# A change to a kernel

A Trainium2 kernel in raw Bass. Each change is traced through the code before it is run; then its result is given, and at the end why.

## The inputs

From the reference program:

~~~python
D_MODEL = 1024
BATCH = 1
SEQ = 512
DEPTH = 1
HEAD_DIM = 64
NORM_EPS = 1e-6
RWKV_HEADS = 8
RWKV_WIDTH = RWKV_HEADS * HEAD_DIM
LORA_DECAY = 64
LORA_AAA = 64
LORA_GATE = 128
RWKV_COLS = 3 * RWKV_WIDTH + LORA_DECAY + LORA_AAA + LORA_GATE
RWKV_SPLITS = (RWKV_WIDTH, 2 * RWKV_WIDTH, 3 * RWKV_WIDTH,
               3 * RWKV_WIDTH + LORA_DECAY, 3 * RWKV_WIDTH + LORA_DECAY + LORA_AAA)
RWKV_GN_EPS = 64e-5
CONV_WIDTH = 512
CONV_K = 3
CONV_COLS = 3 * CONV_WIDTH
ATTN_GROUPS = ((128, 1), (512, 4), (2048, 16))
HEADS_PER_GROUP = 4
ATTN_HEADS = HEADS_PER_GROUP * len(ATTN_GROUPS)
ATTN_WIDTH = ATTN_HEADS * HEAD_DIM
ATTN_COLS = 3 * ATTN_WIDTH
ATTN_OUT_WIDTH = HEADS_PER_GROUP * HEAD_DIM
ALIBI_MAX_EXP = 8.0
N_BRANCH = 3
GATE_COLS = N_BRANCH * D_MODEL
IN_COLS = RWKV_COLS + CONV_COLS + ATTN_COLS + GATE_COLS
IN_SPLITS = (RWKV_COLS, RWKV_COLS + CONV_COLS, RWKV_COLS + CONV_COLS + ATTN_COLS)
D_FF = ((8 * D_MODEL + 767) // 768) * 256
~~~

The reference program's inputs, by name, type and shape:

~~~text
x: float32 [1, 512, 1024]
norm_mix_pre: float32 [1, 1024]
norm_mix_post: float32 [1, 1024]
norm_ffn_pre: float32 [1, 1024]
norm_ffn_post: float32 [1, 1024]
w_in: float32 [1, 1024, 8704]
rwkv_mu: float32 [1, 1792]
rwkv_w0: float32 [1, 512]
rwkv_w_up: float32 [1, 64, 512]
rwkv_a0: float32 [1, 512]
rwkv_a_up: float32 [1, 64, 512]
rwkv_g_up: float32 [1, 128, 512]
rwkv_k_k: float32 [1, 512]
rwkv_k_a: float32 [1, 512]
rwkv_r_k: float32 [1, 8, 64]
rwkv_ln_w: float32 [1, 512]
rwkv_ln_b: float32 [1, 512]
conv_w: float32 [1, 3, 512]
w_branch: float32 [1, 1280, 1024]
w_out: float32 [1, 1024, 1024]
w_ffn_in: float32 [1, 1024, 5632]
w_ffn_out: float32 [1, 2816, 1024]
~~~

## The kernel

This version passes the check below. Parts that the changes do not touch are left out, as marked.

~~~python
import math
from contextlib import ExitStack
import concourse.bass as bass
from concourse import mybir
def hybrid_layer(nc, x, norm_mix_pre, norm_mix_post, norm_ffn_pre, norm_ffn_post, w_in, rwkv_mu,
                 rwkv_w0, rwkv_w_up, rwkv_a0, rwkv_a_up, rwkv_g_up, rwkv_k_k, rwkv_k_a, rwkv_r_k,
                 rwkv_ln_w, rwkv_ln_b, conv_w, w_branch, w_out, w_ffn_in, w_ffn_out, out, spill):
    F = mybir.dt.float32
    R = mybir.dt.float32r
    I32 = mybir.dt.int32
    ALU = mybir.AluOpType
    ACT = mybir.ActivationFunctionType
    AX = mybir.AxisListType.X
    P = 128
    SEQ, D = x.shape[1], x.shape[2]
    NT = SEQ // P
    KT = D // P
    HD = 64
    NH = rwkv_r_k.shape[1]
    RW = NH * HD
    NJ = RW // P
    CW = conv_w.shape[2]
    CJ = CW // P
# ... lines 24 to 30 left out
    RT = rwkv_mu.shape[1] // P
    GATE0 = w_in.shape[2] - 3 * D
    PROJ_T = GATE0 // P
    CONV_T = 0
# ... lines 35 to 41 left out
    PITCH = SEQ + PAD
# ... lines 43 to 54 left out
    S_FIN = S_OUT + N_OUT
    S_FOUT = S_FIN + N_FIN
    N_SLOTS = S_FOUT + N_FOUT
    C_MU = 0
    C_W0 = C_MU + RT
    C_A0 = C_W0 + NJ
    C_KK = C_A0 + NJ
# ... lines 62 to 69 left out
    with ExitStack() as ctx:
        top = [(nc.sbuf_base + 63) // 64 * 64]
        def size(shape):
            return (4 * math.prod(shape[1:]) + 31) // 32 * 32
        def fixed(name, shape, dt=F):
            t = nc.alloc_sbuf_tensor_at(name, shape, dt, offset=top[0])
            top[0] += size(shape)
            return t
        w_raw = fixed("w_raw", [P, 2, SLOT])
        w_hi = fixed("w_hi", [P, 2, SLOT], R)
        w_lo = fixed("w_lo", [P, 2, SLOT], R)
        a_hi = fixed("a_hi", [P, KT, SEQ], R)
# ... lines 82 to 87 stand in the diff
        head_ones = fixed("head_ones", [P, P])
        lora_up = fixed("lora_up", [P, RW])
        g_up = fixed("g_up", [P, RW])
        params = fixed("params", [P, 68])
        stat = fixed("stat", [P, 64])
        small = fixed("small", [P, 128])
        ARENA = top[0]
        def arena(name, shape, offset, dt=F):
            assert ARENA + offset + size(shape) <= nc.sbuf_usable_end, (name, offset)
            return nc.alloc_sbuf_tensor_at(name, shape, dt, offset=ARENA + offset), offset + size(shape)
# ... lines 98 to 104 left out
        AT_C = up32((RT + CJ) * PITCH * 4)
        AT_Q = up32(ATT_T * PITCH * 4)
        y_c, AT_TAIL = arena("y_c", [P, 2, SEQ], AT_YC)
        param_rows, _ = arena("param_rows", [64, P], AT_TAIL + 5 * 4 * SEQ + 4096)
        PITCH4 = 4 * PITCH
        qk_sorted, o = arena("qk_sorted", [P, 2, 4, SEQ], AT_C)
# ... lines 111 to 118 left out
        weights, o = arena("weights", [P, NG, SEQ], AT_ROWS)
        top_row, o = arena("top_row", [P, SEQ], o)
        p_buf, o = arena("p_buf", [P, 2, 2 * SEQ], up32((CONV_T + CJ) * PITCH4))
        pt_buf, o = arena("pt_buf", [P, 2, 2 * SEQ - P], o)
        assert o <= 3 * CJ * PITCH4
        o_win, o = arena("o_win", [P, 2, SEQ], up32((ATT_T + 2) * PITCH4))
        den, o = arena("den", [P, 2, SEQ], o)
        assert o <= (ATT_T + AJ) * PITCH4
        o_dil, o = arena("o_dil", [P, NG - 1, 2, SEQ], up32((ATT_T + AJ + 2) * PITCH4))
# ... lines 128 to 134 stand in the diff
        wt, _ = arena("wt", [P, NH, P], o)
        cum, o = arena("cum", [P, NJ, P], e)
        tt, _ = arena("tt", [P, NH, P], e)
        prev, o = arena("prev", [P, NJ, P], o)
        ep, o = arena("ep", [P, NJ, P], o)
        kk, e = arena("kk", [P, NJ, P], o)
        qb, _ = arena("qb", [P, NH, HD], o)
# ... lines 142 to 161 stand in the diff
        merged, o = arena("merged", [P, KT, SEQ], o)
        g_att, _ = arena("g_att", [P, KT, SEQ], up32((CONV_T + CJ) * PITCH4))
        g_ab, o = arena("g_ab", [P, 2, 2, 2, SEQ], o)
        tmp, o = arena("tmp", [P, 2, SEQ], o)
        x_in, o = arena("x_in", [P, NT, D], AT_C)
        gain_mix, o = arena("gain_mix", [P, D], o)
        f_hi, o = arena("f_hi", [P, FT, SEQ], 0, R)
        f_lo, o = arena("f_lo", [P, FT, SEQ], o, R)
        x1, o = arena("x1", [P, NT, D], o)
# ... lines 171 to 173 left out
        squares, _ = arena("squares", [P, D], o)
# ... lines 175 to 177 left out
        ps = ctx.enter_context(nc.psum_tensor("ps", [P, 8, SEQ], F))
        class Signal:
            def __init__(self, name, per=1):
                self.sem, self.per = ctx.enter_context(nc.semaphore(name)), per
            def at(self, turn=0, k=0):
                return turn * self.per + k + 1
# ... lines 184 to 186 left out
        hi_ready, lo_ready, slot_used = sem("hi_ready"), sem("lo_ready"), sem("slot_used")
# ... lines 188 to 195 left out
        dve_chain, act_chain, pool_chain = sem("dve_chain"), sem("act_chain"), sem("pool_chain")
        consts_ready, params_ready, rows_turned = sem("consts_ready"), sem("params_ready"), sem("rows_turned")
# ... lines 198 to 200 left out
        proj_out = sem("proj_out")
        v_turned, v_ready = sem("v_turned"), sem("v_ready")
        scores_done, scores_max, probs_ready = sem("scores_done"), sem("scores_max"), sem("probs_ready")
        probs_turned, probs_t_ready, pv_done = sem("probs_turned"), sem("probs_t_ready"), sem("pv_done")
        sorted_ready, o_ready, stats_turned = sem("sorted_ready"), sem("o_ready"), sem("stats_turned")
        mix_max, mix_exp, mix_den, spread = sem("mix_max"), sem("mix_exp"), sem("mix_den"), sem("spread")
        y_c_ready = sem("y_c_ready")
        xm_ready, lora_ready, z_done, g_done = Signal("xm_ready"), Signal("lora_ready"), Signal("z_done"), Signal("g_done")
        z_ready, sig_ready, sums_run, exps_ready = Signal("z_ready"), Signal("sig_ready"), Signal("sums_run"), Signal("exps_ready")
# ... lines 210 to 216 stand in the diff
        w_done, w_ready = Signal("w_done"), Signal("w_ready")
        x_done, x_ready = Signal("x_done", 2), Signal("x_ready", 2)
        u_done, u_ready = Signal("u_done", 2), Signal("u_ready", 2)
        s_done, s_ready = Signal("s_done", 2), Signal("s_ready", 2)
        y_done, y_mid, y_sq, y_var = Signal("y_done"), Signal("y_mid"), Signal("y_sq"), Signal("y_var")
        y_std, y_ready, y_turned, y_a_ready = Signal("y_std"), Signal("y_ready"), Signal("y_turned"), Signal("y_a_ready")
        state_zero = sem("state_zero")
        y_hi_ready, y_lo_ready = sem("y_hi_ready"), sem("y_lo_ready")
        att_tile_done = sem("att_tile_done")
# ... lines 226 to 233 left out
        def q_row(gi, hh, which):
            rows, j = slice(HD * (hh % 2), HD * (hh % 2) + HD), hh // 2
            if gi == 0:
                return proj[rows, ATT_T + which * AJ + j, PAD:PAD + SEQ]
            return qk_sorted[rows, which, 2 * (gi - 1) + j]
        def sort_tokens(ap):
            return ap.rearrange("p (i r) -> p r i", r=STRIDE)
        def unsort(ap):
            return ap.rearrange("p (r i) -> p i r", r=STRIDE)
        def by_group(gi, ap):
            return ap if gi == 0 else unsort(ap)
        def token_blocks(ap):
# ... lines 246 to 251 stand in the diff
        def blocks(gi):
            if gi == 0:
                return [(n, k) for n in range(NT) for k in range(max(0, n - 1), n + 1)]
            return [(r, r) for r in range(NT)]
        PART_ORDER = [*range(2 * NJ, BT), *range(2 * NJ)]
        top_of = lambda gi, t=slice(0, NT): small[:, 0:NG * NT * HG].rearrange("p (g t h) -> p g t h", g=NG, t=NT)[:, gi, t]
        sum_of = lambda gi, t=slice(0, NT): stat[:, 0:NG * NT * HG].rearrange("p (g t h) -> p g t h", g=NG, t=NT)[:, gi, t]
        less_top = lambda u: small[:, 48 + NT * (u % 2):48 + NT * (u % 2) + NT]
        class Chain:
            def __init__(self, eng, s):
                self.eng, self.sem, self.base, self.k, self.per, self.turn = eng, s, 0, 0, 0, 0
            def link(self, ins):
                self.k += 1
                ins.then_inc(self.sem, 1)
                self.eng.wait_ge(self.sem, self.turn * self.per + self.base + self.k)
# ... lines 267 to 270 left out
            def end(self, turns):
# ... lines 272 to 279 left out
        def _(sp):
# ... lines 281 to 283 left out
            wf = w_ffn_in[0].rearrange("(k p) (half n c) -> half n p k c", p=P, c=P, half=2)
            wd = w_ffn_out[0].rearrange("(n k p) c -> n p k c", p=P, k=2)
            def load(n, parts):
# ... lines 287 to 289 left out
                for dst, src in parts:
                    sp.dma_start(dst, src).then_inc(raw_loaded[b], 16)
# ... lines 292 to 343 left out
            sp.dma_start(gain_mix[:], norm_mix_post.broadcast_to((P, D))).then_inc(gains_loaded, 16)
            sp.dma_start(gain_ffn[:], norm_ffn_post.broadcast_to((P, D))).then_inc(gain_ffn_loaded, 16)
            wf2 = w_ffn_in[0].rearrange("(k p) (half n two c) -> n two half p k c", p=P, c=P, half=2, two=2)
            with sp.Fori(0, N_FIN // 2, 1) as i:
                for b in range(2):
                    par.b = (S_FIN + b) % 2
                    dst = w_raw[:, par.b].rearrange("p (k half c) -> p k half c", k=KT, half=2)
                    load(i * 2 + (S_FIN + b), [(dst[:, :, 0], wf2[i, b, 0]), (dst[:, :, 1], wf2[i, b, 1])])
# ... lines 352 to 362 left out
        def _(pool):
# ... lines 364 to 367 left out
            link(g.memset(causal[:], 1.0))
# ... lines 369 to 373 left out
            for half in range(2):
                rows = slice(HD * half, HD * half + HD)
                link(g.memset(head_ones[rows, rows], 1.0))
            link(g.memset(chunk_run[:].rearrange("p (n c) -> p n c", c=HD)[:, :, 0:1], 0.0))
            for inclusive in range(2):
                link(g.affine_select(out=causal[:, inclusive], in_=causal[:, inclusive], compare_op=ALU.is_gt,
                                fill=0.0, base=inclusive, pattern=[[1, P]], channel_multiplier=-1))
            for lv in range(LEVELS):
                b = 1 << lv
                nb = HD // b
                m = level_mask[:, lv].rearrange("p (n b) -> p n b", b=b)
                link(g.affine_select(out=m, in_=m, compare_op=ALU.is_ge, fill=0.0, base=-b,
                                pattern=[[-2 * b, nb], [0, b]], channel_multiplier=1))
            for lv in range(LEVELS):
                b = 1 << lv
                nb = HD // b
# ... lines 390 to 396 stand in the diff
            with pool.Fori(0, S_REST // 2 + 1, 1) as i:
                for b in range(2):
                    low(i * 2 + b, b)
            pool.wait_ge(y_a_ready.sem, NT)
            g.iota(dist_i[:], [[-1, 2 * P]], base=P, channel_multiplier=1).then_inc(dist_ready, 1)
            link(g.memset(head_rows[:], 1.0))
            link(g.affine_select(out=head_rows[:], in_=head_rows[:], compare_op=ALU.is_ge, fill=0.0, base=0,
                                 pattern=[[1, 2 * P]], channel_multiplier=-HD))
            g.affine_select(out=head_rows[:], in_=head_rows[:], compare_op=ALU.is_ge, fill=0.0, base=HD - 1,
# ... lines 406 to 410 left out
        def _(act):
# ... lines 412 to 414 left out
            def high(n, loaded, b):
# ... lines 416 to 418 left out
                s.copy(w_hi[:, b], w_raw[:, b]).then_inc(hi_ready, 1)
            def root_mean_square(src, junk, c, done):
                link(s.activation(junk, src, ACT.Square, accum_out=stat[:, c:c + 1]))
# ... lines 422 to 429 left out
            def normed(turn, src, dst, f32, junk, ready, ahead):
                lag = 1 if turn else 0
                for i in range(NT + 2):
                    ahead(i)
                    j = i - lag
                    if 0 <= j < NT:
                        ready(j)
                        root_mean_square(src[:, j], junk, S_X + j, root_ready)
                    if turn == 1 and 0 <= j < NT:
                        act.wait_ge(rstd_ready, j + 1)
                        s.activation(dst[:, j], src[:, j], ACT.Copy, scale=stat[:, S_X + j:S_X + j + 1]).then_inc(h_ready, 1)
                    if i >= 2:
                        c = slice((i - 2) * P, (i - 1) * P)
                        act.wait_ge(scaled, turn * NT + i - 1)
                        s.copy(a_hi[:, :, c], f32[:, :, c]).then_inc(a_hi_ready, 1)
            rows = [(rwkv_mu[0], RT, C_MU), (rwkv_w0[0], NJ, C_W0), (rwkv_a0[0], NJ, C_A0), (rwkv_k_k[0], NJ, C_KK),
                    (rwkv_k_a[0], NJ, C_KA), (norm_mix_pre[0], KT, C_PRE), (norm_ffn_pre[0], KT, C_FPRE)]
            for src, n, c in rows:
                act.dma_start(param_rows[c:c + n, :], src.rearrange("(a b) -> a b", b=P)).then_inc(rows_loaded, 16)
# ... lines 449 to 459 left out
            act.dma_start(ln_wb[:, 0], rwkv_ln_w.broadcast_to((P, RW))).then_inc(ln_loaded, 16)
            act.dma_start(ln_wb[:, 1], rwkv_ln_b.broadcast_to((P, RW))).then_inc(ln_loaded, 16)
# ... lines 462 to 464 left out
            def rwkv(T):
                def need(sig_, k=0):
                    act.wait_ge(sig_.sem, sig_.at(T, k))
                def evacuate(q):
                    k, half = q // 2, q % 2
                    b = k % 2
                    if half == 0:
# ... lines 472 to 476 left out
                    s.copy(spill_buf[:, b, half], ps[:, 6 + half]).then_inc(spill_copied, 1)
                    if half == 1:
# ... lines 479 to 483 left out
                s.activation(xm[0:HD, RT - 2], xm[0:HD, RT - 2], ACT.Tanh)
                s.activation(xm[:, RT - 1], xm[:, RT - 1], ACT.Sigmoid).then_inc(lora_ready.sem, 1)
                need(kk_ready)
                s.activation(sq[:], kk[:], ACT.Square).then_inc(sq_ready.sem, 1)
                evacuate(0)
                need(z_ready)
                s.activation(sig[:], sig[:], ACT.Sigmoid).then_inc(sig_ready.sem, 1)
                need(g_done)
                s.copy(g_tok[:], ps[:, 2].rearrange("p (h c) -> p h c", h=NH)).then_inc(g_ready.sem, 1)
                evacuate(1)
                need(sums_run)
                s.activation(ep[:], cum[:], ACT.Exp, scale=-DECAY)
                s.activation(prev[:], prev[:], ACT.Exp, scale=-DECAY)
                s.activation(cum[:], cum[:], ACT.Exp, scale=DECAY).then_inc(exps_ready.sem, 1)
                evacuate(2)
                need(ssq_ready)
                s.activation(sq[:], sq[:], ACT.Sqrt).then_inc(norm_ready.sem, 1)
# ... lines 501 to 519 stand in the diff
                s.activation(y2[:], y1[:], ACT.Square).then_inc(y_sq.sem, 1)
                evacuate(9)
                need(y_var)
                s.activation(small[:, 48:48 + NH], small[:, 48:48 + NH], ACT.Sqrt).then_inc(y_std.sem, 1)
                evacuate(10)
                evacuate(11)
                need(y_turned)
                dst = y_a[:].rearrange("p j (t c) -> p j t c", c=P)
                s.copy(dst[:, :, T], ps[:, 0].rearrange("p (j c) -> p j c", j=NJ)).then_inc(y_a_ready.sem, 1)
            act.wait_ge(state_zero, 1)
            passes(act, rwkv, NT)
            left = spill[2 * NT * PER_T:].rearrange("(n two) p s -> n p two s", two=2)
            def keep(m, bank):
# ... lines 533 to 535 left out
                s.copy(spill_buf[:, b], ps[:, bank:bank + 2]).then_inc(spill_copied, 2)
# ... lines 537 to 541 left out
            def sort_heads(which):
                if which == 0:
                    act.wait_ge(qkv_loaded, 16)
                for j in range(4):
                    s.copy(qk_sorted[:, which, j].rearrange("p (r i) -> p r i", r=STRIDE),
                           sort_tokens(cols(ATT_T + which * AJ + 2 + j)[:, 0])).then_inc(sorted_ready, 1)
            n_units = len(ATT_UNITS)
            for u in range(n_units + 1):
                if u < n_units:
                    gi, hh = ATT_UNITS[u]
                    act.wait_ge(scores_max, u + 1)
                    for t in range(NT):
                        if gi == 0:
                            c = slice(2 * P * t + (P if t == 0 else 0), 2 * P * (t + 1))
                        else:
                            c = slice(P * t, P * (t + 1))
# ... lines 558 to 562 left out
                if u > 0:
# ... lines 564 to 567 left out
                    if ATT_UNITS[w][0] == 0:
                        s.copy(pt_buf[:, w % 2], ps[:, 4:6].rearrange("p a b -> p (a b)")[:, 0:2 * SEQ - P]).then_inc(probs_t_ready, 1)
                    else:
                        s.copy(pt_buf[:, w % 2, 0:SEQ], ps[:, 4 + w % 2]).then_inc(probs_t_ready, 1)
# ... lines 572 to 577 left out
            for t in PART_ORDER:
                if t >= 2 * NJ:
                    act.wait_ge(y_c_ready, t - 2 * NJ + 1)
                s.copy(y_hi[:, t], y_part(t)).then_inc(y_hi_ready, 1)
# ... lines 582 to 589 left out
            for g in range(N_MERGE):
                high(S_MERGE + g + 2, raw_value(S_MERGE + g + 2), (S_MERGE + g) % 2)
                act.wait_ge(pair_merged, g + 1)
                s.copy(a_hi[:, 2 * g:2 * g + 2], merged[:, 2 * g:2 * g + 2]).then_inc(merged_ready, 1)
# ... lines 594 to 600 left out
            def ffn_in(i):
                for b in range(2):
# ... lines 603 to 608 left out
                    dst = f_hi[:].rearrange("p (n two) t -> p n two t", two=2)
                    s.copy(dst[:, i, b], f_act[:]).then_inc(f_hi_ready, 1)
# ... lines 611 to 622 left out
        def _(dve):
# ... lines 624 to 630 left out
            def add_normed(t, turn, xin, gain, dst, done):
# ... lines 632 to 634 left out
                v.tensor_tensor(dst[:, t], xin[:, t], row[:], ALU.add).then_inc(done, 1)
                dve.wait_ge(done, t + 1)
            def normed(turn, c_gain, f32, base, ahead):
                lag = 1 if turn else 0
                for i in range(NT + 2):
# ... lines 640 to 646 left out
                    if i >= 2:
                        c = slice((i - 2) * P, (i - 1) * P)
                        dve.wait_ge(a_hi_ready, turn * NT + i - 1)
                        v.tensor_tensor(a_lo[:, :, c], f32[:, :, c], a_hi[:, :, c].bitcast(F), ALU.subtract).then_inc(a_lo_ready, 1)
                    if 1 <= i <= NT:
                        t = i - 1
                        dve.wait_ge(turned, turn * NT + t + 1)
                        v.tensor_tensor(f32[:, :, t * P:(t + 1) * P],
                                        ps[:, 2 * t:2 * t + 2].rearrange("p a (b c) -> p (a b) c", c=P),
                                        over(params[:, c_gain:c_gain + KT], (P, KT, P)), ALU.mult).then_inc(scaled, 1)
            v.memset(stat[:, S_EPS:S_EPS + 1], NORM_EPS).then_inc(eps_ready, 1)
            dve.wait_ge(rows_turned, 1)
            link(v.tensor_copy(params[:, 0:N_ROWS], ps[:, 7, 0:N_ROWS]))
            v.tensor_scalar(params[:, C_OMKA:C_OMKA + NJ], params[:, C_KA:C_KA + NJ], -1.0, 1.0, ALU.mult, ALU.add).then_inc(params_ready, 1)
            normed(0, C_PRE, h_f32, 0, lambda i: None)
            dve.wait_ge(a_lo_ready, NT)
            link(v.memset(proj[:, 0:RT, 0:PAD], 0.0))
            for n in range(N_RWKV):
                dve.wait_ge(slot_used, n + 1)
# ... lines 666 to 671 stand in the diff
            def rwkv(T):
                def need(sig_, k=0):
                    dve.wait_ge(sig_.sem, sig_.at(T, k))
                r_, k_, v_ = xm[:, 0:NJ], xm[:, NJ:2 * NJ], xm[:, 2 * NJ:3 * NJ]
                four = (P, NJ, P)
                def par(c, n=NJ):
                    return over(params[:, c:c + n], (P, n, P))
                now = proj[:, 0:RT, PAD:PITCH].rearrange("p j (t c) -> p j t c", c=P)[:, :, T]
                before = proj[:, 0:RT, PAD - 1:PITCH - 1].rearrange("p j (t c) -> p j t c", c=P)[:, :, T]
                link(v.tensor_tensor(xm[:], before, now, ALU.subtract))
                link(v.tensor_tensor(xm[:], xm[:], par(C_MU, RT), ALU.mult))
                v.tensor_tensor(xm[:], xm[:], now, ALU.add).then_inc(xm_ready.sem, 1)
                need(xm_ready)
                v.tensor_tensor(kk[:], k_, par(C_KK), ALU.mult).then_inc(kk_ready.sem, 1)
                need(z_done)
                v.tensor_tensor(sig[:, 0], ps[:, 0].rearrange("p (j t) -> p j t", j=NJ), par(C_W0), ALU.add)
                v.tensor_tensor(sig[:, 1], ps[:, 1].rearrange("p (j t) -> p j t", j=NJ), par(C_A0), ALU.add).then_inc(z_ready.sem, 1)
                need(ssq_done)
                need(sq_ready)
                v.tensor_scalar(sq[:], ps[:, 3].rearrange("p (j t) -> p j t", j=NJ), 1e-12, None, ALU.max).then_inc(ssq_ready.sem, 1)
                need(sig_ready)
                link(v.tensor_tensor_scan(cum[:].rearrange("p j t -> p (j t)"), chunk_run[:],
                                          sig[:, 0].rearrange("p j t -> p (j t)"), 0.0, ALU.mult, ALU.add))
                v.tensor_tensor(prev[:], cum[:], sig[:, 0], ALU.subtract).then_inc(sums_run.sem, 1)
                link(v.tensor_tensor(k2[:], sig[:, 1], par(C_KA), ALU.mult))
                link(v.tensor_tensor(k2[:], k2[:], par(C_OMKA), ALU.add))
                link(v.tensor_tensor(k2[:], k2[:], k_, ALU.mult))
                link(v.tensor_tensor(rk[:], r_, k2[:], ALU.mult))
                link(v.tensor_tensor(rk[:], rk[:], par(C_RK), ALU.mult))
# ... lines 701 to 711 stand in the diff
                                    ends[:, c].broadcast_to((P, NJ, 2)),
                                    head_ones[:, ::HD].unsqueeze(1).broadcast_to((P, NJ, 2)), ALU.mult)
                v.scalar_tensor_tensor(out=ar[:, :, 0], in0=kk[:], scalar=-1.0, in1=prev[:], op0=ALU.mult,
# ... lines 715 to 729 stand in the diff
                    else:
                        need(q_done, lv - 1)
                        src = ps[:, 0].rearrange("p (h c) -> p h c", h=NH)
                    v.tensor_tensor(qb[:], src, level_mask[:, lv].unsqueeze(1).broadcast_to((P, NH, HD)),
                                    ALU.mult).then_inc(q_ready.sem, 1)
                    dst = first_half[lv](tt[:])
                    if lv == 0:
                        need(q_ready, 0)
                        add = qb[:].rearrange("p h (n b) -> p h n b", b=1)
                    else:
                        need(t_done, lv - 1)
                        add = ps[:, 1].rearrange("p (h n b) -> p h n b", h=NH, b=1 << lv)
                    hn = "p h n b -> p (h n) b"
                    v.tensor_tensor(dst.rearrange(hn), dst.rearrange(hn), add.rearrange(hn), ALU.add).then_inc(t_ready.sem, 1)
                    if lv < LEVELS - 1:
                        need(t_ready, lv)
                        v.transpose(wt[:], tt[:]).then_inc(tt_turned.sem, 1)
                for c in range(2):
                    need(s_done, c)
                    link(v.tensor_tensor(state[:], state[:], ps[:, 2].rearrange("p (j h v) -> p j h v", j=NJ, h=2), ALU.add))
                    st = state[:].rearrange("p j h v -> p (j h) v")
                    v.tensor_tensor(st, st, over(small[:, 64 + 8 * c:72 + 8 * c], (P, NH, HD)), ALU.mult).then_inc(s_ready.sem, 1)
                need(y_done)
                y_ps = ps[:, 5].rearrange("p (h v) -> p h v", h=NH)
                full = (P, NH, HD)
                link(v.tensor_reduce(small[:, 40:40 + NH], y_ps, AX, ALU.add))
                link(v.tensor_scalar(small[:, 40:40 + NH], small[:, 40:40 + NH], 1.0 / HD, None, ALU.mult))
                v.tensor_tensor(y1[:], y_ps, over(small[:, 40:40 + NH], full), ALU.subtract).then_inc(y_mid.sem, 1)
# ... lines 758 to 764 stand in the diff
                lnw = [ln_wb[:, k].rearrange("p (h v) -> p h v", h=NH) for k in range(2)]
                link(v.tensor_tensor(y1[:], y1[:], lnw[0], ALU.mult))
                link(v.tensor_tensor(y1[:], y1[:], lnw[1], ALU.add))
                link(v.tensor_tensor(y1[:], y1[:], y2[:], ALU.add))
                need(g_ready)
                v.tensor_tensor(y1[:], y1[:], g_tok[:], ALU.mult).then_inc(y_ready.sem, 1)
                need(y_ready)
            ch.loop(25)
            def rwkv_pass(T):
# ... lines 774 to 776 left out
            ch.end(NT)
# ... lines 778 to 825 left out
            for u, (gi, hh) in enumerate(ATT_UNITS):
# ... lines 827 to 831 left out
                if gi == 0:
# ... lines 833 to 836 left out
                    link(v.scalar_tensor_tensor(out=pb[:, 1:NT], in0=sc[:, 1:NT], scalar=HD ** -0.5,
                                                in1=bias_win[:, hh].unsqueeze(1).broadcast_to((P, NT - 1, 2 * P)),
# ... lines 839 to 841 left out
                else:
                    pb = p_buf[:, u % 2, 0:SEQ].rearrange("p (n c) -> p n c", c=P)
                    link(v.scalar_tensor_tensor(out=pb, in0=ps[:, sb].rearrange("p (n c) -> p n c", c=P), scalar=HD ** -0.5,
                                                in1=bias_dil[:, (gi - 1) * HG + hh].unsqueeze(1).broadcast_to((P, NT, P)),
# ... lines 846 to 852 left out
            row4 = slice(0, HG)
# ... lines 854 to 879 left out
            for i, t in enumerate(PART_ORDER):
# ... lines 881 to 890 left out
            for g in range(N_MERGE):
                dve.wait_ge(slot_used, S_MERGE + g + 1)
                dve.wait_ge(g_ab_ready, g + 1)
                pair = merged[:, 2 * g:2 * g + 2]
                for br in range(2):
                    b0 = 4 * (g % 2) + 2 * br
                    link(v.tensor_tensor(tmp[:], ps[:, b0:b0 + 2], g_ab[:, g % 2, br], ALU.mult))
                    last = v.tensor_tensor(pair, pair, tmp[:], ALU.add)
# ... lines 899 to 902 left out
                v.tensor_tensor(a_lo[:, 2 * g:2 * g + 2], pair, a_hi[:, 2 * g:2 * g + 2].bitcast(F), ALU.subtract).then_inc(a_lo_ready, 1)
# ... lines 904 to 906 left out
            def ffn_in(i):
                for b in range(2):
                    n = i * 2 + b
                    bank = (S_FIN + b) % 2 * 2
                    dve.wait_ge(silu_sig, n + 1)
                    link(v.tensor_tensor(f_act[:], f_sig[:], ps[:, bank], ALU.mult))
                    v.tensor_tensor(f_act[:], f_act[:], ps[:, bank + 1], ALU.mult).then_inc(f_act_ready, 1)
# ... lines 914 to 923 left out
            ch.end(N_FIN // 2)
# ... lines 925 to 928 left out
        def _(pe):
            t_ = nc.tensor
            def three(dst, w0, w1, a0, a1, first, last):
                t_.matmul(dst, w0, a0, start=first, stop=False)
                t_.matmul(dst, w0, a1, start=False, stop=False)
                return t_.matmul(dst, w1, a0, start=False, stop=last)
            def by_channel(b, bank, ahi, alo, col_tiles=2):
                wh = w_hi[:, b].rearrange("p (k c) -> p k c", k=KT)
                wl = w_lo[:, b].rearrange("p (k c) -> p k c", k=KT)
                for m in range(col_tiles):
                    c = slice(m * P, (m + 1) * P)
                    for k in range(KT):
                        last = three(ps[:, bank + m], wh[:, k, c], wl[:, k, c], ahi[:, k], alo[:, k], k == 0, k == KT - 1)
                return last
            def by_token(b, ahi, alo, first, final, order=range(NT), before=lambda t: None):
                wh = w_hi[:, b].rearrange("p (k c) -> p k c", k=2)
                wl = w_lo[:, b].rearrange("p (k c) -> p k c", k=2)
                for t in order:
                    before(t)
                    s_ = slice(t * P, (t + 1) * P)
                    for k in range(2):
                        for half in range(2):
                            c = slice(half * SEQ, (half + 1) * SEQ)
                            last = three(ps[:, 2 * t + half], ahi(k)[:, s_], alo(k)[:, s_], wh[:, k, c], wl[:, k, c],
# ... lines 953 to 956 left out
            pe.wait_ge(consts_ready, 1)
            pe.wait_ge(rows_loaded, 16 * 9)
            t_.transpose(ps[:, 7, 0:N_ROWS], param_rows[0:N_ROWS, :], ident[0:N_ROWS, 0:N_ROWS]).then_inc(rows_turned, 1)
            def turn_rows(src, turn):
                for t in range(NT):
                    pe.wait_ge(h_ready, turn * NT + t + 1)
                    for k in range(KT):
                        last = t_.transpose(ps[:, 2 * t + k // 4, k % 4 * P:(k % 4 + 1) * P], src[:, t, k * P:(k + 1) * P], ident[:])
# ... lines 965 to 984 left out
            def rwkv(T):
                def need(sig_, k=0):
                    pe.wait_ge(sig_.sem, sig_.at(T, k))
                def heads(t, h):
                    r = slice(HD * (h % 2), HD * (h % 2) + HD)
                    return t[r, h // 2]
                units = iter(range(2 * PER_T * KT))
                def fill(count):
                    for _ in range(count):
                        u = next(units)
                        q, kt = u // KT, u % KT
                        k, half = q // 2, q % 2
# ... lines 997 to 1003 left out
                        c = slice(half * P, (half + 1) * P)
                        last = three(ps[:, 6 + half], wh[:, kt, c], wl[:, kt, c], a_hi[:, kt], a_lo[:, kt], kt == 0, kt == KT - 1)
                        if kt == KT - 1:
                            last.then_inc(slot_used if half else first_tile, 1)
                fill(12)
                need(lora_ready)
                for j in range(NJ):
                    c = slice(j * P, (j + 1) * P)
                    t_.matmul(ps[:, 0, c], lora_up[0:HD, c], xm[0:HD, RT - 2], start=True, stop=True)
                for j in range(NJ):
                    c = slice(j * P, (j + 1) * P)
                    last = t_.matmul(ps[:, 1, c], lora_up[HD:P, c], xm[HD:P, RT - 2], start=True, stop=True)
                last.then_inc(z_done.sem, 1)
                t_.matmul(ps[:, 2], xm[:, RT - 1], g_up[:], start=True, stop=True).then_inc(g_done.sem, 1)
                fill(2)
                need(sq_ready)
# ... lines 1020 to 1050 stand in the diff
                    need(q_ready, lv)
                    need(tt_turned, lv - 1)
                    for h in range(NH):
                        last = t_.matmul(ps[:, 1, h * HD:(h + 1) * HD], wt[:, h], qb[:, h], start=True, stop=True)
                    last.then_inc(t_done.sem, 1)
                    fill(2)
                need(t_ready, LEVELS - 1)
                for h in range(NH):
                    last = t_.transpose(ps[:, 3 + h // 4, h % 4 * P:(h % 4 + 1) * P], tt[:, h], ident[:])
                last.then_inc(w_done.sem, 1)
# ... lines 1061 to 1100 stand in the diff
                fill(21)
                need(y_ready)
                for j in range(NJ):
                    last = t_.transpose(ps[:, 0, j * P:(j + 1) * P], y1[:, 2 * j:2 * j + 2].rearrange("p h v -> p (h v)"), ident[:])
                last.then_inc(y_turned.sem, 1)
            passes(pe, rwkv, NT)
            pe.wait_ge(y_a_ready.sem, NT)
            def left(m, bank):
                pe.wait_ge(lo_ready, S_REST + m + 1)
                by_channel((S_REST + m) % 2, bank, a_hi, a_lo).then_inc(slot_used, 1)
# ... lines 1111 to 1114 left out
            for t in range(AJ):
                vt = cols(ATT_T + 2 * AJ + t)[:, 0]
                for blk in range(NT):
                    src = vt[:, blk * P:(blk + 1) * P] if t < 2 else sort_tokens(vt)[:, blk]
                    last = t_.transpose(ps[:, t, blk * P:(blk + 1) * P], src, ident[:])
                last.then_inc(v_turned, 1)
            pe.wait_ge(v_ready, AJ)
            def scores(u):
# ... lines 1123 to 1126 left out
                for n in range(NT):
                    if gi == 0:
                        k0 = max(0, n - 1)
                        dst = ps[:, 2 * (u % 2) + n // 2, (n % 2) * 2 * P + (P if n == 0 else 0):(n % 2 + 1) * 2 * P]
                    else:
                        k0 = n
                        dst = ps[:, 2 * (u % 2), n * P:(n + 1) * P]
                    last = t_.matmul(dst, q[:, n * P:(n + 1) * P], k[:, k0 * P:(n + 1) * P], start=True, stop=True)
                last.then_inc(scores_done, 1)
            def outputs(u):
# ... lines 1137 to 1140 left out
                rows = slice(HD * (hh % 2), HD * (hh % 2) + HD)
                bl = blocks(gi)
                for i, (n, k) in enumerate(bl):
                    vt = cols(ATT_T + 2 * AJ + 2 * gi + hh // 2)[:, 0, k * P + HD * (hh % 2):k * P + HD * (hh % 2) + HD]
                    last = t_.matmul(ps[rows, 6 + u // 2 % 2, n * P:(n + 1) * P], vt, pt_buf[:, u % 2, i * P:(i + 1) * P],
# ... lines 1146 to 1149 left out
            for u, (gi, hh) in enumerate(ATT_UNITS):
# ... lines 1151 to 1155 left out
                for i, (n, k) in enumerate(blocks(gi)):
                    c = slice(P * (n + k + 1), P * (n + k + 2)) if gi == 0 else slice(P * n, P * (n + 1))
                    bank = 4 + (i // 4 if gi == 0 else u % 2)
                    last = t_.transpose(ps[:, bank, i % 4 * P:(i % 4 + 1) * P], p_buf[:, u % 2, c], ident[:])
# ... lines 1160 to 1165 left out
            for gi in range(NG):
                for t in range(NT):
                    t_.transpose(ps[0:HG, gi, t * P:(t + 1) * P], top_of(gi, t), ident[:])
                    last = t_.transpose(ps[0:HG, NG + gi, t * P:(t + 1) * P], sum_of(gi, t), ident[:])
# ... lines 1170 to 1172 left out
            def spread_rows(dst, rows, j):
                return t_.matmul(dst, head_rows[0:HG, j * P:(j + 1) * P], rows, start=True, stop=True)
# ... lines 1175 to 1191 left out
            for m in range(KT):
                c = slice(m * P, (m + 1) * P)
# ... lines 1194 to 1197 left out
            for g in range(N_MERGE):
# ... lines 1199 to 1206 left out
                for br in range(2):
                    for m in range(2):
                        c = slice(m * P, (m + 1) * P)
# ... lines 1210 to 1260 left out
~~~

## The check

Each version is built for the chip and then run in the instruction-level simulator with its race detector on. The run must end, and the outputs must be finite and agree with the reference within bounds. A version can fail by a data race, a semaphore race, a deadlock, NaN or inf, wrong values, a read of memory that it has not written, or a refusal by the build. The simulator fills memory that was never written with NaN and refuses most reads of bytes that still belong to an earlier tile. The race detector takes semaphore waits and drains, with what follows from them, as order. Queue order serves between TensorE's matmuls and transposes, except in the row-tile case below; on another engine it does not order a compute instruction's write after an earlier compute instruction's read, whatever the distance. It also counts as data races, when nothing orders them, two engines on one PSUM bank and 32-partition quadrant, reads included; two matmuls from different row tiles of one tiling mode into one bank and quadrant; and two Pool instructions in which different Q7 cores both read or both write the same 16 partitions, the cores being counted from each operand's start partition. A wait on an engine's compute instruction covers its earlier compute instructions. Most reads of SBUF or PSUM bytes last written under another tensor's name are refused, padding included.

## Change 1, to the kernel above

~~~diff
--- before.py
+++ after.py
@@ -82,6 +82,7 @@
         a_lo = fixed("a_lo", [P, KT, SEQ], R)
         ident = fixed("ident", [P, P])
         causal = fixed("causal", [P, 2, P])
+        causal_chunk = fixed("causal_chunk", [P, 2, HD])
         chunk_run = fixed("chunk_run", [P, SEQ])
         head_rows = nc.alloc_sbuf_tensor_at("head_rows", [P, 2 * P], F, offset=top[0])
         level_mask = fixed("level_mask", [P, LEVELS, HD])
@@ -128,7 +129,9 @@
         assert o <= (ATT_T + 2 * AJ) * PITCH4
         spill_buf, o = arena("spill_buf", [P, 2, 2, SEQ], AT_S)
         assert o <= AT_C
-        mt, o = arena("mt", [P, NH, 4, P], AT_C)
+        mt, o = arena("mt", [P, NH, 2, 2, HD], AT_C)
+        mab, o = arena("mab", [P, NH, P], o)
+        bk_tok, o = arena("bk_tok", [P, 2, NJ, P], o)
         assert o <= AT_Q
         xm, o = arena("xm", [P, RT, P], AT_Q)
         sig, e = arena("sig", [P, 2, NJ, P], o)
@@ -142,20 +145,16 @@
         sq, o = arena("sq", [P, NJ, P], e)
         xs, _ = arena("xs", [P, NH, HD], e)
         k2, e = arena("k2", [P, NJ, P], o)
-        us, _ = arena("us", [P, NH, HD], o)
         ar, o = arena("ar", [P, NJ, 2, P], e)
-        bd, o = arena("bd", [P, NJ, P], o)
-        kd, o = arena("kd", [P, NJ, P], o)
-        b_tok, o = arena("b_tok", [P, NJ, P], o)
-        v_tok, o = arena("v_tok", [P, NH, HD], o)
+        bkd, o = arena("bkd", [P, NJ, 2 * P], o)
+        uv, o = arena("uv", [P, 2, NH, HD], o)
         assert o <= AT_YC, (o, AT_YC)
         rk, o = arena("rk", [P, NJ, P], AT_TAIL)
-        k_tok, o = arena("k_tok", [P, NJ, P], o)
         state, o = arena("state", [P, NJ, 2, HD], o)
         g_tok, o = arena("g_tok", [P, NH, HD], o)
         y1, o = arena("y1", [P, NH, HD], o)
         y2, o = arena("y2", [P, NH, HD], o)
-        ln_wb, o = arena("ln_wb", [P, 2, RW], o)
+        ln_wb, o = arena("ln_wb", [P, 2, RW], o + 4 * NJ * P)
         y_a, o = arena("y_a", [P, NJ, SEQ], o)
         y_hi, o = arena("y_hi", [P, BT, SEQ], AT_C, R)
         y_lo, o = arena("y_lo", [P, BT, SEQ], o, R)
@@ -210,7 +209,7 @@
         kk_ready, sq_ready, ssq_done, ssq_ready = Signal("kk_ready"), Signal("sq_ready"), Signal("ssq_done"), Signal("ssq_ready")
         norm_ready, ops_ready, g_ready = Signal("norm_ready"), Signal("ops_ready"), Signal("g_ready")
         toks_done, toks_ready, bonus_done = Signal("toks_done"), Signal("toks_ready"), Signal("bonus_done")
-        mt_done, mt_ready = Signal("mt_done", NH), Signal("mt_ready", NH)
+        mt_done, mt_ready = Signal("mt_done", NH // 2), Signal("mt_ready", NH // 2)
         q_done, q_ready = Signal("q_done", LEVELS - 1), Signal("q_ready", LEVELS)
         t_done, t_ready = Signal("t_done", LEVELS - 1), Signal("t_ready", LEVELS)
         tt_turned = Signal("tt_turned", LEVELS - 1)
@@ -246,6 +245,10 @@
             return ap.rearrange("p (i r) -> p i r", r=STRIDE)
         def over(ap, shape):
             return ap.unsqueeze(2).broadcast_to(shape)
+        MT_PAIRS = [(0, 2), (1, 3), (4, 6), (5, 7)]
+        mt_bank = lambda h: (1, 2, 3, 1)[[h in pair for pair in MT_PAIRS].index(True)]
+        own = [slice(HD * c, HD * c + HD) for c in range(2)]
+        other = [own[1], own[0]]
         first_half = [lambda t, b=1 << l: t.rearrange("p h (n two b) -> p h n two b", two=2, b=b)[:, :, :, 0, :]
                       for l in range(LEVELS)]
         ATT_UNITS = [(gi, hh) for gi in range(NG) for hh in range(HG)]
@@ -390,7 +393,13 @@
                 m = level_mask[:, lv].rearrange("p (n b) -> p n b", b=b)
                 link(g.affine_select(out=m, in_=m, compare_op=ALU.is_ge, fill=0.0, base=2 * b - 1,
                                 pattern=[[2 * b, nb], [0, b]], channel_multiplier=-1))
-            g.memset(causal[0:HD, :, HD:P], 0.0).then_inc(consts_ready, 1)
+            for half in range(2):
+                r = slice(HD * half, HD * half + HD)
+                last = g.tensor_copy(causal_chunk[r], causal[r, :, r])
+                if half == 0:
+                    link(last)
+            last.then_inc(consts_ready, 1)
+            pool.wait_ge(consts_ready, 1)
             def low(n, b):
                 pool.wait_ge(hi_ready, n + 1)
                 g.tensor_tensor(w_lo[:, b], w_raw[:, b], w_hi[:, b].bitcast(F), ALU.subtract).then_inc(lo_ready, 1)
@@ -501,19 +510,21 @@
                 for q in (3, 4, 5):
                     evacuate(q)
                 need(toks_done)
-                s.copy(b_tok[:], ps[:, 4].rearrange("p (h c) -> p h c", h=NJ))
-                s.copy(k_tok[:], ps[:, 5].rearrange("p (h c) -> p h c", h=NJ))
-                s.copy(v_tok[:], ps[:, 0].rearrange("p (h c) -> p h c", h=NH)).then_inc(toks_ready.sem, 1)
+                for c in range(2):
+                    s.copy(bk_tok[:, c], ps[:, 4 + c].rearrange("p (h c) -> p h c", h=NJ))
+                for c in range(2):
+                    last = s.copy(uv[own[c], c], ps[own[c], 0].rearrange("p (h c) -> p h c", h=NH))
+                last.then_inc(toks_ready.sem, 1)
                 evacuate(6)
                 evacuate(7)
                 need(w_done)
                 s.copy(wt[:], ps[:, 3:5].rearrange("p a (h t) -> p (a h) t", t=P)).then_inc(w_ready.sem, 1)
                 for c in range(2):
-                    r = slice(HD * c, HD * c + HD)
+                    r = other[c]
                     need(x_done, c)
                     s.copy(xs[r], ps[r, 4].rearrange("p (h v) -> p h v", h=NH)).then_inc(x_ready.sem, 1)
                     need(u_done, c)
-                    s.copy(us[r], ps[r, 1].rearrange("p (h v) -> p h v", h=NH)).then_inc(u_ready.sem, 1)
+                    s.copy(uv[r, c], ps[r, 1].rearrange("p (h v) -> p h v", h=NH)).then_inc(u_ready.sem, 1)
                     if c == 0:
                         evacuate(8)
                 need(y_mid)
@@ -666,6 +677,7 @@
                 v.tensor_copy(cols(2 * n, 2), ps[:, 2 * (n % 2):2 * (n % 2) + 2]).then_inc(proj_out, 1)
             dve.wait_ge(proj_out, N_RWKV)
             dve.wait_ge(consts_ready, 1)
+            link(v.memset(mab[:], 0.0))
             v.memset(state[:], 0.0).then_inc(state_zero, 1)
             dve.wait_ge(state_zero, 1)
             dve.wait_ge(ln_loaded, 32)
@@ -701,11 +713,12 @@
                 need(norm_ready)
                 link(v.reciprocal(sq[:], sq[:]))
                 link(v.tensor_tensor(kk[:], kk[:], sq[:], ALU.mult))
-                link(v.tensor_tensor(bd[:], kk[:], sig[:, 1], ALU.mult))
+                link(v.tensor_tensor(sq[:], kk[:], sig[:, 1], ALU.mult))
                 need(exps_ready)
                 v.tensor_tensor(ar[:, :, 1], r_, ep[:], ALU.mult)
-                v.tensor_tensor(kd[:], k2[:], cum[:], ALU.mult)
-                v.tensor_tensor(bd[:], bd[:], cum[:], ALU.mult)
+                four_way = lambda t: t.rearrange("p j (x t) -> p j x t", t=HD)
+                v.tensor_tensor(four_way(bkd[:])[:, :, 0::3], four_way(k2[:]), four_way(cum[:]), ALU.mult)
+                v.tensor_tensor(bkd[:, :, HD:HD + P], sq[:], cum[:], ALU.mult)
                 ends = ep[:].rearrange("p j (c t) -> p c j t", t=HD)[:, :, :, HD - 1:HD]
                 for c in range(2):
                     v.tensor_tensor(small[:, 64 + 8 * c:72 + 8 * c].rearrange("p (j h) -> p j h", h=2),
@@ -715,15 +728,22 @@
                                        op1=ALU.mult).then_inc(ops_ready.sem, 1)
                 need(ops_ready)
                 link(v.tensor_copy(tt[:], ident[:].unsqueeze(1).broadcast_to((P, NH, P))))
-                for h in range(NH):
-                    need(mt_done, h)
-                    v.tensor_tensor(mt[:, h].rearrange("p (a b) t -> p a b t", a=2),
-                                    ps[:, 1 + h % 3].rearrange("p (a b t) -> p a b t", a=2, b=2),
-                                    causal[:].unsqueeze(1).broadcast_to((P, 2, 2, P)), ALU.mult).then_inc(mt_ready.sem, 1)
+                for i, pair in enumerate(MT_PAIRS):
+                    need(mt_done, i)
+                    hs = slice(pair[0], pair[1] + 1, 2)
+                    m_ps = ps[:, mt_bank(pair[0])].rearrange("p (h c a t) -> p h c a t", h=2, c=2, a=2)
+                    for c in range(2):
+                        r = other[c]
+                        v.tensor_tensor(mab[r, hs, r], m_ps[r, :, c, 0],
+                                        causal_chunk[r, 0].unsqueeze(1).broadcast_to((HD, 2, HD)), ALU.mult)
+                    v.tensor_tensor(mt[:, hs].rearrange("p h c a t -> p h c (a t)"),
+                                    m_ps.rearrange("p h c a t -> p h c (a t)"),
+                                    causal_chunk[:].rearrange("p a t -> p (a t)").unsqueeze(1).unsqueeze(1).broadcast_to((P, 2, 2, P)),
+                                    ALU.mult).then_inc(mt_ready.sem, 1)
                 need(bonus_done)
                 link(v.tensor_copy(small[:, 56:56 + NH], ps[:, 5, 0:NH]))
-                need(mt_ready, NH - 1)
-                link(v.transpose(wt[:], mt[:, :, 0]))
+                need(mt_ready, NH // 2 - 1)
+                link(v.transpose(wt[:], mab[:]))
                 for lv in range(LEVELS):
                     if lv == 0:
                         src = first_half[0](wt[:]).rearrange("p h n b -> p h (n b)")
@@ -758,7 +778,10 @@
                 need(y_sq)
                 link(v.tensor_reduce(small[:, 48:48 + NH], y2[:], AX, ALU.add))
                 v.tensor_scalar(small[:, 48:48 + NH], small[:, 48:48 + NH], 1.0 / HD, GN_EPS, ALU.mult, ALU.add).then_inc(y_var.sem, 1)
-                link(v.tensor_tensor(y2[:], v_tok[:], over(small[:, 56:56 + NH], full), ALU.mult))
+                for c in range(2):
+                    r = own[c]
+                    last = v.tensor_tensor(y2[r], uv[r, c], over(small[r, 56:56 + NH], (HD, NH, HD)), ALU.mult)
+                link(last)
                 need(y_std)
                 link(v.reciprocal(small[:, 48:48 + NH], small[:, 48:48 + NH]))
                 link(v.tensor_tensor(y1[:], y1[:], over(small[:, 48:48 + NH], full), ALU.mult))
@@ -1020,31 +1043,33 @@
                 t_.matmul(ps[:, 3], head_ones[:], sq[:].rearrange("p j t -> p (j t)"), start=True, stop=True).then_inc(ssq_done.sem, 1)
                 fill(34)
                 need(ops_ready)
-                for dst, src in ((4, bd[:]), (5, kd[:]), (0, xm[:, 2 * NJ:3 * NJ])):
+                for dst, src in ((4, bkd[:, :, 0:P]), (5, bkd[:, :, P:2 * P]), (0, xm[:, 2 * NJ:3 * NJ])):
                     for j in range(NJ):
                         last = t_.transpose(ps[:, dst, j * P:(j + 1) * P], src[:, j], ident[:])
                 last.then_inc(toks_done.sem, 1)
                 for h in range(NH):
-                    bank = 1 + h % 3
                     if h == 1:
                         need(g_ready)
-                    if h >= 3:
-                        need(mt_ready, h - 3)
-                    rhs = heads(ar, h).rearrange("p a t -> p (a t)")
-                    t_.matmul(ps[:, bank, 0:2 * P], heads(bd, h), rhs, start=True, stop=True)
-                    t_.matmul(ps[:, bank, 2 * P:4 * P], heads(kd, h), rhs, start=True, stop=True).then_inc(mt_done.sem, 1)
+                    if h == 5:
+                        need(mt_ready, 0)
+                    for c in range(2):
+                        col = h // 2 % 2 * 2 * P + c * P
+                        last = t_.matmul(ps[:, mt_bank(h), col:col + P], heads(bkd, h)[:, c * P:(c + 1) * P],
+                                         heads(ar, h)[:, :, own[c]], start=True, stop=True)
+                    if h // 2 % 2:
+                        last.then_inc(mt_done.sem, 1)
                 fill(2)
                 need(toks_ready)
                 for j in range(NJ):
                     last = t_.matmul(ps[:, 5, 2 * j:2 * j + 2], rk[:, j], head_ones[:, ::HD], start=True, stop=True)
                 last.then_inc(bonus_done.sem, 1)
-                need(mt_ready, NH - 1)
+                need(mt_ready, NH // 2 - 1)
                 fill(2)
                 for lv in range(1, LEVELS):
                     need(t_ready, lv - 1)
                     for h in range(NH):
                         rhs = tt[:, h].rearrange("p (n two b) -> p n two b", two=2, b=1 << lv)[:, :, 0]
-                        last = t_.matmul(ps[:, 0, h * HD:(h + 1) * HD].rearrange("p (n b) -> p n b", b=1 << lv), mt[:, h, 0], rhs,
+                        last = t_.matmul(ps[:, 0, h * HD:(h + 1) * HD].rearrange("p (n b) -> p n b", b=1 << lv), mab[:, h], rhs,
                                          start=True, stop=True)
                     last.then_inc(q_done.sem, 1)
                     fill(1)
@@ -1061,40 +1086,35 @@
                 fill(2)
                 need(w_ready)
                 for c in range(2):
-                    r = slice(HD * c, HD * c + HD)
+                    r, ru = own[c], other[c]
                     if c > 0:
                         need(s_ready, c - 1)
                     elif not isinstance(T, int):
                         pe.wait_ge(s_ready.sem, T * 2)
-                    def pair(dst, a):
-                        for j in range(NJ):
-                            t_.matmul(ps[r, dst, j * P:(j + 1) * P], ar[:, j, a, r], state[:, j].rearrange("p h v -> p (h v)"),
+                    def from_state(dst, rows, a, js=range(NJ)):
+                        for j in js:
+                            t_.matmul(ps[rows, dst, j * P:(j + 1) * P], ar[:, j, a, r], state[:, j].rearrange("p h v -> p (h v)"),
                                       start=(j == 0), stop=False, skip_group_check=True)
-                    def each(dst, lhs, rhs, end=False, rows=slice(0, P), hs=range(NH)):
-                        for h in hs:
-                            last = t_.matmul(ps[r, dst, h * HD:(h + 1) * HD], lhs[rows, h, r], rhs[rows, h], start=False, stop=end,
-                                             skip_group_check=True)
-                        return last
-                    pair(4, 0)
-                    each(4, mt[:, :, 2], v_tok, True).then_inc(x_done.sem, 1)
-                    pair(5, 1)
-                    each(5, mt[:, :, 3], v_tok, hs=range(NH - 1))
+                    from_state(4, ru, 0)
+                    for h in range(NH):
+                        last = t_.matmul(ps[ru, 4, h * HD:(h + 1) * HD], mt[r, h, c, 0], uv[r, c, h], start=False, stop=True,
+                                         skip_group_check=True)
+                    last.then_inc(x_done.sem, 1)
+                    from_state(5, r, 1, range(NJ - 1))
                     need(x_ready, c)
-                    each(5, mt[:, :, 3], v_tok, hs=range(NH - 1, NH))
+                    from_state(5, r, 1, range(NJ - 1, NJ))
                     for h in range(NH):
-                        last = t_.matmul(ps[r, 1, h * HD:(h + 1) * HD], wt[r, h, r], xs[r, h],
-                                         start=True, stop=True)
+                        last = t_.matmul(ps[ru, 1, h * HD:(h + 1) * HD], wt[ru, h, ru], xs[ru, h], start=True, stop=True)
                     last.then_inc(u_done.sem, 1)
                     fill(1)
                     need(u_ready, c)
                     for j in range(NJ):
-                        cj = slice(j * P, (j + 1) * P)
-                        uj = us[r, 2 * j:2 * j + 2].rearrange("p h v -> p (h v)")
-                        vj = v_tok[r, 2 * j:2 * j + 2].rearrange("p h v -> p (h v)")
-                        t_.matmul(ps[:, 2, cj], b_tok[r, j], uj, start=True, stop=False)
-                        last = t_.matmul(ps[:, 2, cj], k_tok[r, j], vj, start=False, stop=True)
+                        last = t_.matmul(ps[:, 2, j * P:(j + 1) * P], bk_tok[:, c, j],
+                                         uv[:, c, 2 * j:2 * j + 2].rearrange("p h v -> p (h v)"), start=True, stop=True)
                     last.then_inc(s_done.sem, 1)
-                    last = each(5, mt[:, :, 1], us, True, r)
+                    for h in range(NH):
+                        last = t_.matmul(ps[r, 5, h * HD:(h + 1) * HD], mt[:, h, c, 1], uv[:, c, h], start=False, stop=True,
+                                         skip_group_check=True)
                     if c == 1:
                         last.then_inc(y_done.sem, 1)
                     fill(2)
~~~

### Trace

1. The diff in order, with no judgement.
 - Adds the fixed tensor `causal_chunk` [P,2,64].
 - Reshapes `mt` to [P,8,2,2,64]; adds `mab` [P,8,128] and `bk_tok` [P,2,4,128].
 - Drops `us`, `bd`, `kd`, `b_tok`, `v_tok` and `k_tok`; adds `bkd` [P,4,256] and `uv` [P,2,8,64]; shifts `ln_wb`.
 - Halves `mt_done`/`mt_ready` to 4 per pass; adds `MT_PAIRS`, `mt_bank`, `own` and `other`.
 - Pool: two copies of causal blocks, `consts_ready` on the second, and a new wait.
 - ACT: copies into `bk_tok` and `uv`; x and u use rows `other[c]`.
 - DVE: `mab` memset, `sq` as a temporary, `bkd` products, four pair steps, split `y2`.
 - PE: transposes of `bkd`, score matmuls per chunk, and a new x, u, state and y order.

2. Space. `mt`+`mab`+`bk_tok` = 8192+4096+4096 = 16384 B, the size of the old `mt`. `ar`+`bkd`+`uv` = 4096·3 = 12288 B, equal to the old 4096+4·2048. `k_tok` leaves 2048 B, and `ln_wb` adds `4 * NJ * P` = 2048, so `ln_wb` and `y_a` stay put. Growth is the 512 B of `causal_chunk`; the total rests on left-out lines and cannot be formed.

3. Pool. The earlier selects on `causal` are linked. `tensor_copy(causal_chunk[r], causal[r, :, r])` with r=64:128 counts its cores from partition 64, so its cores differ from those of a 128-row operation. Is it ordered against its neighbours? The first copy is linked before it, and `pool.wait_ge(consts_ready, 1)` stands before the first `low`. Closed. The values are t−p+inclusive>0 inside each 64-block, on both halves. The removed zeroing of `causal[0:HD, :, HD:P]` matters to no printed reader, since only the diagonal blocks are now read.

4. Layout of `bkd`. `four_way(...)[:, :, 0::3]` puts k of chunk 0 at columns 0:64 and k of chunk 1 at 192:256; columns 64:192 hold b0, b1. Slice c=0 is [k0,b0] and c=1 is [b1,k1]: k lies on `own[c]`, b on `other[c]`. `uv[own[c], c]` receives v and `uv[other[c], c]` receives u, in agreement. The transposes of columns 0:128 and 128:256 into banks 4 and 5 give `bk_tok[:, 0]` and `bk_tok[:, 1]` in the same order.

5. `sq` as temporary. The `kk` product reads `sq` and is linked before `sq` is rewritten; that rewrite is linked before `bkd` reads it. The ssq matmul's read was waited for by `ssq_done`. Its alias `xs` is written by ACT only after `x_done`, which lies behind `ops_ready`. `tt` overlays `cum` and `prev`, but DVE waits `ops_ready` before writing `tt`. Closed.

6. Score matmuls by hand. h=0: bank 1, columns 0:128 and 128:256, rows 0:64. h=1: bank 2, rows 64:128, after `g_ready`. h=2: bank 1, columns 256:512, increments `mt_done` to 1; h=3: bank 2, to 2. h=4: bank 3. h=5: bank 1 from rows 64:128, a different row tile from h=0 and 2. What orders it? `need(mt_ready, 0)` comes after DVE waited for h=2 and read the pair. h=6 makes 3, h=7 makes 4. No cycle: pair 0 needs only h=2. Banks 1 and 3 are freed from z and ssq reads by `ops_ready`. The Trainium skill's PSUM page makes bank × quadrant the collision unit and requires synchronisation between row tiles; each bank has one row tile until that wait.

7. DVE pairs. `m_ps` is (h,c,a,t) = 2·2·2·64 = 512, matching the columns above. `hs` for (5,7) selects heads 5 and 7. `mab[r, hs, r]` with r=`other[c]` takes the strict b·a block; its halves are swapped but it stays block diagonal. Is the rest of `mab` ever unwritten? `link(v.memset(mab[:], 0.0))` writes all of it after `proj_out`, and no printed line places another tensor on it inside the loop. Readers wait for `mt_ready` 3, which covers the earlier `mab` writes. The level masks work in aligned blocks up to 64 over all 128 tokens, so swapped halves invert consistently.

8. Chain count against `ch.loop(25)`. xm 2, scan 1, k2 3, rk 2, reciprocal/kk/sq 3, tt 1, small 1, transpose 1, state 4 because c runs twice. That is 18, then reduce, scale, reduce, y2, reciprocal, y1, two lnw and one add make 27.

9. Correction to step 8: the state `link` appears once per c, its second operation carrying `s_ready`, so state contributes 2. The sum is 16+9 = 25. It agrees; the `mab` link lies before the loop.

10. Chunk loop, c=0: `from_state(4, ru, 0)` writes rows 64:128 with start only at j=0, which clears bank 4 on quadrants 2 and 3. `mt[r, h, c, 0]` and `uv[r, c, h]` on rows 0:64 add k·a times v there. For c=1, rows 64:128 write quadrants 0 and 1, so the two row tiles meet no common quadrant. u uses `wt[ru, h, ru]` and `xs[ru, h]` into `ps[ru, 1]`, again separate quadrants per c. ACT reads the same `r = other[c]` after `x_done` and `u_done`.

11. Bank 5: `from_state(5, r, 1, ...)` starts at j=0 and adds j=3 after `x_ready`; the others find cleared bits and overwrite. The bonus read in bank 5 precedes `t_ready`, which PE waited for. y then adds `mt[:, h, c, 1]` times `uv[:, c, h]` over 128 rows: k·v plus b·u, inclusive mask. Both `uv` halves exist after `u_ready`. The state matmul over 128 rows equals the old two, and cross-head blocks are still zeroed through `small[:, 64...]`.

12. Reuse across passes. ACT rewrites `uv` after `toks_done`, behind `ops_ready`, so DVE's `y2` read and PE's y matmuls are past. `mt` is rewritten after DVE waited `y_done`. The `y2` halves read `uv[r, c]` after `y_sq`, an ACT increment later than the v copies; the final link covers both halves, and every operand starts on the same quadrant.

13. Operands: `heads(ar, h)[:, :, own[c]]` is [64,2,64], 128 moving columns for a 128-column output written flat. Element counts agree, and the Trainium skill does not say more on shape. DVE patterns have at most three free dimensions, as the old mask multiply had.

14. Weighing: no fault follows from the printed lines. The riskiest access is h=5 writing bank 1 from the other row tile while pair 0 was being read there, closed by `need(mt_ready, 0)`. What remains is 512 B of space and the flat output shape. The forecast is that it passes.

Verdict before the run: it passes the check (chance of passing: 85 in 100).

### Result

The version passed the check.

## Why change 1 passed

A near version failed with a data race:

~~~text
RaceCondition: Serialization hazard (Pool instruction with Q7 core 0 reading SBUF partitions 64-79 then Pool instruction with Q7 core 4 reading SBUF partitions 64-79): the earlier instruction is Pool instruction #30 and engine Pool is only synchronized with Pool instructions through #29 when the current instruction issues; two Q7 cores both reading, or both writing, the same 16 SBUF partitions at the same time can corrupt data and hang the Pool engine (seen on trn2 hardware). Make the Pool engine wait for the earlier instruction's completion before it issues the current one.
Earlier instruction:
[cut]
~~~

From that version to this one:

~~~diff
--- before.py
+++ after.py
@@ -400,4 +400,5 @@
                     link(last)
             last.then_inc(consts_ready, 1)
+            pool.wait_ge(consts_ready, 1)
             def low(n, b):
                 pool.wait_ge(hi_ready, n + 1)
~~~

The place most easily broken is the new Pool pair of copies. With r starting at partition 64, `g.tensor_copy(causal_chunk[r], causal[r, :, r])` has Q7 core 0 on partitions 64-79, while the next Pool work, `g.tensor_tensor(w_lo[:, b], ...)` in `low`, starts at partition 0 and puts core 4 there. The first `low` waits only on `hi_ready`, which ACT raises after its own copy, before ACT has waited for anything that follows Pool's copies, so it says nothing about Pool.

The first copy is linked before the second; the second increments `consts_ready`, and `pool.wait_ge(consts_ready, 1)` makes Pool wait for it before the first `low`.

The near version lacked that line. Its message has core 0, then core 4, reading 64-79, with Pool synchronized only through #29. The one added line waits for the second copy, so the earlier instruction, #30, is that copy; #29 is then the linked first copy, and the later one, the next Pool work, is the first `low`. The message is cut here before it shows any operands.

The deciding rule, that two cores may not both read the same 16 partitions unordered, comes from the message. The Trainium skill's GPSIMD page adds that consecutive Pool instructions are no barrier between cores. The old kernel's Pool setup before `low` ended with `g.memset(causal[0:HD, :, HD:P], 0.0)`, starting at partition 0 like `low`, so core k kept its own partitions and no wait was needed there. Behaviour on a chip was not run.

The trace in hindsight. Step 3 decided it: it noted that the copy from partition 64 counts its cores differently, and closed it with the `consts_ready` wait. It did not name the 64-79 pair. Step 14 ranked the h=5 write into bank 1 as riskiest; that risk is real and closed by `need(mt_ready, 0)`, but the near version broke at the Pool copies.

Step 8 is false: "state 4 because c runs twice". The `link` runs once per c, so state gives 2 and the sum is 25, not 27; step 9 corrected this.

Step 2 left the space total open on left-out lines, and step 13 took the flat output shape without a rule. The result settles both for the build and the simulator.

To carry over. When a Pool operation is changed to start at a partition other than that of its neighbours, check that a wait or an explicit drain on Pool itself covers its completion before the next Pool instruction reads the same 16 partitions that it reads, or writes the same 16 that it writes, through another core.
